# A change to a kernel

A Trainium2 kernel in raw Bass. Each change is traced through the code before it is run; then its result is given, and at the end why.

## The inputs

From the reference program:

~~~python
D_MODEL = 1024
BATCH = 1
SEQ = 512
DEPTH = 1
D_MIX = D_MODEL
D_HGRN = D_MIX // 2
N_HGRN_HEADS = 4
HGRN_HEAD_DIM = D_HGRN // N_HGRN_HEADS
D_CONV = D_MIX - D_HGRN
N_CONV_GROUPS = 8
CONV_WIDTH = 31
D_FF = 2816
CHUNK = 64
ALPHA = (2.0 * DEPTH) ** 0.25
BETA = (8.0 * DEPTH) ** -0.25
LN_EPS = 1e-5
RMS_EPS = 1e-6
D_IN = 4 * D_HGRN + 2 * D_CONV
_first_inputs = first_inputs
_narrow_inputs = first_inputs
D_MIX_2 = D_MODEL
GM_HEADS = 8
GM_WIDTH = D_MIX_2 // 2
GM_HEAD_DIM = GM_WIDTH // GM_HEADS
GM_CHUNK = 128
DN_HEADS = 4
DN_WIDTH = D_MIX_2 - GM_WIDTH
DN_HEAD_DIM = DN_WIDTH // DN_HEADS
DN_CHUNK = 64
CONV_K = 4
COL_GM = 0
COL_Q = COL_GM + 2 * GM_WIDTH
COL_K = COL_Q + DN_WIDTH
COL_V = COL_K + DN_WIDTH
COL_Z = COL_V + DN_WIDTH
COL_A = COL_Z + DN_WIDTH
COL_B = COL_A + DN_HEADS
D_IN_2 = COL_B + DN_HEADS
PEER_HEADS = 8
N_KEYS = 128
N_EXPERTS = N_KEYS * N_KEYS
PEER_QUERY_DIM = 256
PEER_HALF = PEER_QUERY_DIM // 2
PEER_TOPK = 16
PEER_BLOCK = 128
def setup_inputs(seed=0):
    out = dict(first_inputs(seed))
    for name, value in second_inputs(seed + 1).items():
        if name != "x":
            out[name + "_2"] = value
    for name, value in third_inputs(seed + 2).items():
        if name != "x":
            out[name + "_3"] = value
    return out
def setup_inputs(seed=0):
    import zlib
    import numpy as np
    out = dict(_drawn_inputs(seed))
    spreads = {}
    factors = {'norm1_w_2': 3.101,
     'meta_tokens_3': 3.191,
     'norm1_w_3': 8.0,
     'ret_norm_w_3': 6.246,
     'conv_b_3': 54.947,
     'dt_bias_3': 7.789,
     'a_log_3': 8.0,
     'd_skip_3': 39.491,
     'ssd_norm_w_3': 35.536,
     'norm2_w_3': 14.357,
     'norm2_w_2': 4.016,
     'peer_u_2': 2.917}
    for name, (base, spread) in spreads.items():
        noise = np.random.default_rng([zlib.crc32(name.encode()), seed]).standard_normal(out[name].shape)
        drawn = base * np.exp(spread * noise) if base else spread * noise
        out[name] = jnp.asarray(drawn.astype(out[name].dtype))
    for name, factor in factors.items():
        out[name] = (out[name] * factor).astype(out[name].dtype)
    return out
~~~

## The kernel

This version passes the check below. Parts that the changes do not touch are left out, as marked.

~~~python
import math
from contextlib import ExitStack
import concourse.bass as bass
from concourse import mybir
F32 = mybir.dt.float32
F32R = mybir.dt.float32r
BF16 = mybir.dt.bfloat16
I32 = mybir.dt.int32
U32 = mybir.dt.uint32
ACT = mybir.ActivationFunctionType
ALU = mybir.AluOpType
AX = mybir.AxisListType
P = 128
# ... lines 14 to 16 left out
DB = D // P
# ... lines 18 to 26 left out
    def sems(self, ctx, *names):
        self.n += 1
        new = [self.nc.alloc_semaphore(f"{name}_{self.n}") for name in names]
        self.used += new
        return new
# ... lines 32 to 35 left out
    def sb(self, ctx, name, shape, dt=F32):
        self.n += 1
        before = self.at
# ... lines 39 to 46 left out
    def sb_right(self, ctx, name, shape, dt=F32):
# ... lines 48 to 55 left out
    def __init__(self, p, ctx, name, shape, lined=True):
# ... lines 57 to 70 left out
class Rows(Parts):
# ... lines 72 to 74 left out
class Section(Parts):
    def __init__(self, parts, a, b):
        self.hi, self.lo = parts.hi[:, a:b, :], parts.lo[:, a:b, :]
class Tally:
    def __init__(self, p, squares, slot=0):
        self.p, self.squares, self.total, self.scratch = p, squares, p.tally[:, slot, :], p.tally[:, 1 - slot, :]
        self.updated, self.added = p.sems(None, "updated", "added")
        if squares:
            (self.squared,) = p.sems(None, "squared")
        p.nc.gpsimd.memset(self.total, 0.0).then_inc(self.added, 1)
    def take(self, dve, x, n):
        nc = self.p.nc
        dve.wait_ge(self.updated, n + 1)
        dve.wait_ge(self.added, n + 1)
        if self.squares:
            nc.vector.tensor_tensor(self.scratch, at_block(x, n), at_block(x, n), ALU.mult).then_inc(self.squared, 1)
            dve.wait_ge(self.squared, n + 1)
# ... lines 92 to 97 stand in the diff
        self.updated, self.added, self.apart, self.squared, self.collected = p.sems(
            None, "updated", "added", "apart", "squared", "collected")
    def place(self, ctx):
        self.tiles = self.p.sb(ctx, "apart", [P, 2, T])
    def act_out(self, act, i, j, n, psum, bank_free):
        if 1 <= n < DB - 1:
            act.wait_ge(self.apart, n)
            self.p.nc.scalar.activation(self.tiles[:, n % 2, :], self.tiles[:, n % 2, :], ACT.Square).then_inc(self.squared, 1)
    def collect(self, dve, n):
        nc = self.p.nc
        dve.wait_ge(self.squared, n)
# ... lines 109 to 113 left out
    def take(self, dve, x, n):
        nc = self.p.nc
        dve.wait_ge(self.updated, n + 1)
        if n == 0:
            nc.vector.tensor_copy(self.total, x[:, 0, :]).then_inc(self.added, 1)
            return
        if n < DB - 1:
            nc.vector.tensor_tensor(self.tiles[:, n % 2, :], x[:, n, :], x[:, 0, :], ALU.subtract).then_inc(self.apart, 1)
        dve.wait_ge(self.added, n)
        nc.vector.tensor_tensor(self.total, self.total, x[:, n, :], ALU.add).then_inc(self.added, 1)
        if n >= 2:
            self.collect(dve, n - 1)
# ... lines 126 to 132 stand in the diff
    def tensor(self, pe):
        pass
    def scalar(self, act):
        for k in range(self.kb):
            if self.arrived is not None:
                act.wait_ge(self.arrived[k], 16)
            self.p.nc.scalar.activation(self.parts.hi[:, k, :], self.src[:, k, :], ACT.Copy).then_inc(self.hi_ready, 1)
    def vector(self, dve, first_weights=None, second_weights=None):
        if first_weights is not None:
            first_weights()
            second_weights()
# ... lines 144 to 150 stand in the diff
        self.sums = p.ps(ctx, "sums", [P, 512])
        self.hi_ready, self.lo_ready, self.eps_set, self.summed, self.rooted, self.rstd_ready = p.sems(
            ctx, "hi_ready", "lo_ready", "eps_set", "summed", "rooted", "rstd_ready")
    def tensor(self, pe):
        self.p.nc.tensor.matmul(self.sums[:], self.p.ones, self.tally.total, start=True, stop=True).then_inc(self.summed, 1)
    def scalar(self, act):
        nc = self.p.nc
        for k in range(self.kb):
            nc.scalar.activation(self.parts.hi[:, k, :], self.src[:, k, :], ACT.Copy, scale=self.gain[:, k:k + 1]) \
# ... lines 160 to 164 left out
        nc.scalar.activation(self.rstd, self.sums[:], ACT.Sqrt, bias=self.eps_col[:, 0:1], scale=1.0 / (self.kb * P)) \
            .then_inc(self.rooted, 1)
    def vector(self, dve, first_weights, second_weights):
# ... lines 168 to 170 left out
        for k in range(self.kb):
            dve.wait_ge(self.hi_ready, k + 1)
            nc.vector.scalar_tensor_tensor(out=self.parts.lo[:, k, :], in0=self.src[:, k, :], scalar=self.gain[:, k:k + 1],
                                           in1=self.parts.hi[:, k, :].bitcast(F32), op0=ALU.mult, op1=ALU.subtract) \
                .then_inc(self.lo_ready, 1)
        second_weights()
# ... lines 177 to 183 stand in the diff
        self.gain, self.bias, self.center, self.func = gain, bias, center, func
        self.parts, self.first, self.after = parts, first, after
        self.tally, self.lo_from = tally, lo_from
        self.sums_of = 1 if tally is not None and not center else kb
# ... lines 188 to 193 left out
        self.sums = p.ps(ctx, "sums", [P, 2 if center else 1, halves, 512])[:] if sums is None else sums
        if root_in_bank:
            self.rstd = self.sums[:, 1 if center else 0, 0, 0:width]
# ... lines 197 to 202 left out
        if center:
            self.mean_ready, self.centered = p.sems(ctx, "mean_ready", "centered")
# ... lines 205 to 213 left out
    def total(self, s):
        n = self.spans[0][1]
        return self.sums[:, s, 0, 0:n] if len(self.spans) == 1 else self.sums[:, s, :, 0:n]
# ... lines 217 to 219 left out
    def tensor(self, pe):
        nc, kb = self.p.nc, self.kb
        if self.center and self.tally is not None:
            nc.tensor.matmul(self.total(0), self.p.ones, self.tally.total, start=True, stop=True).then_inc(self.mean_ready, 1)
# ... lines 224 to 230 left out
        if self.sums_of == 1:
            nc.tensor.matmul(self.total(0), self.p.ones, self.tally.total, start=True, stop=True).then_inc(self.sq_used, 1)
# ... lines 233 to 239 left out
    def scalar(self, act):
        nc, kb, center = self.p.nc, self.kb, self.center
        act.wait_ge(self.eps_set, 1)
        nc.scalar.activation(self.eps_col[:, 1:2], self.eps_col[:, 0:1], ACT.Sqrt)
        for k in range(kb if self.sums_of == kb else 0):
            if center:
                act.wait_ge(self.centered, k + 1)
# ... lines 247 to 253 left out
        nc.scalar.activation(self.halved(self.rstd), self.total(1 if center else 0), ACT.Sqrt, bias=self.eps_col[:, 0:1],
                             scale=1.0 / (kb * P)).then_inc(self.rms_ready, 1)
# ... lines 256 to 267 left out
    def vector(self, dve, first_weights=None, second_weights=None):
        nc, kb = self.p.nc, self.kb
        lag = 3 if self.dst is not None else min(2, self.slots - 1)
        nc.vector.memset(self.eps_col[:, 0:1], self.eps).then_inc(self.eps_set, 1)
        if self.center:
            dve.wait_ge(self.mean_ready, 1)
            for k in range(kb):
                nc.vector.scalar_tensor_tensor(out=self.halved(self.dst[:, k, :]), in0=self.total(0), scalar=-1.0 / (kb * P),
                                               in1=self.halved(self.src[:, k, :]), op0=ALU.mult, op1=ALU.add) \
                    .then_inc(self.centered, 1)
        if first_weights is not None and self.sums_of == kb:
            first_weights()
            second_weights()
# ... lines 281 to 285 left out
        x = self.dst if self.center else self.src
        for k in range(kb + lag):
# ... lines 288 to 292 left out
            if self.parts is not None and k >= lag:
                dve.wait_ge(self.hi_ready, k - lag + 1)
                self.parts.rest(nc, (slice(None), k - lag, slice(self.first, self.first + self.width)), self.out(k - lag)) \
                    .then_inc(self.lo_ready, 1)
        dve.wait_ge(self.scaled, kb)
# ... lines 298 to 307 stand in the diff
        pe.wait_ge(self.negative, 1)
        pe.wait_ge(self.squared, 1)
        nc.tensor.matmul(self.total(1), self.minus[:, 0:P], self.within, start=True, stop=False)
        pe.wait_ge(self.joined, 1)
        nc.tensor.matmul(self.total(1), self.p.ones, m.squares, start=False, stop=False)
        pe.wait_ge(self.squared, 3)
        nc.tensor.matmul(self.total(1), self.p.ones, self.between, start=False, stop=True).then_inc(self.sq_used, 1)
    def scalar(self, act):
        nc = self.p.nc
        act.wait_ge(self.eps_set, 1)
        nc.scalar.activation(self.eps_col[:, 1:2], self.eps_col[:, 0:1], ACT.Sqrt)
# ... lines 319 to 330 stand in the diff
                                       op0=ALU.mult, op1=ALU.add).then_inc(self.deviated, 1)
        nc.vector.tensor_tensor(self.last, x[:, DB - 1, :], x[:, 0, :], ALU.subtract).then_inc(self.deviated, 1)
        dve.wait_ge(self.mean_ready, 1)
        nc.vector.scalar_tensor_tensor(out=self.between, in0=self.total(0), scalar=-1.0 / P, in1=m.total,
                                       op0=ALU.mult, op1=ALU.add).then_inc(self.deviated, 1)
# ... lines 336 to 366 stand in the diff
        self.both = p.sb(ctx, "both_gains", [P, DB])
        self.scale = p.sb(ctx, "scale", [P, 2, T])
        self.eps = p.sb(ctx, "eps", [P, 2])
        self.warm = p.sb(ctx, "warm", [P, 1])
# ... lines 371 to 381 left out
    def scalar(self, act):
        nc = self.p.nc
        for n in range(2 * DB):
            k = 2 * (n // 4) + n % 2
            gain = self.gain1[:, k:k + 1] if n % 4 >= 2 else 1.0
            nc.scalar.activation(self.squares[:, n, :], self.x[:, k, :], ACT.Square, scale=gain).then_inc(self.sq_ready, 1)
# ... lines 388 to 398 left out
    def vector(self, dve, first_weights, second_weights):
# ... lines 400 to 408 left out
        nc.vector.tensor_scalar(self.scale[:, 0, :], self.sums[:, 0, :], RMS_EPS, None, ALU.mult).then_inc(self.renewed, 1)
        dve.wait_ge(self.renewed, 1)
        nc.vector.tensor_tensor(self.scale[:, 0, :], self.scale[:, 0, :], self.sums[:, 1, :], ALU.add).then_inc(self.merged, 1)
        first_weights()
        dve.wait_ge(self.rooted, 1)
        nc.vector.reciprocal(self.scale[:, 0, :], self.scale[:, 0, :]).then_inc(self.inverted, 1)
        dve.wait_ge(self.inverted, 1)
        dve.wait_ge(self.prepared, 3)
        for k in range(DB + 2):
            if k < DB:
                nc.vector.scalar_tensor_tensor(out=self.squares[:, k, :], in0=self.x[:, k, :], scalar=self.both[:, k:k + 1],
                                               in1=self.scale[:, 0, :], op0=ALU.mult, op1=ALU.mult).then_inc(self.scaled, 1)
# ... lines 421 to 424 left out
        second_weights()
        dve.wait_ge(self.scaled, DB)
    def renew(self, dve, n):
        nc = self.p.nc
        if n == 1:
            dve.wait_ge(self.rooted, 2)
            nc.vector.reciprocal(self.scale[:, 1, :], self.scale[:, 1, :]).then_inc(self.inverted, 1)
            dve.wait_ge(self.inverted, 2)
        if 2 <= n < DB + 2:
            k = n - 2
            nc.vector.scalar_tensor_tensor(out=self.x[:, k, :], in0=self.x[:, k, :], scalar=self.gain1[:, k:k + 1],
# ... lines 436 to 442 stand in the diff
    def tensor(self, pe):
        pass
    def scalar(self, act):
        nc, n = self.p.nc, self.width
        nc.scalar.activation(self.dst.hi[:, :, 0:n], self.src.hi[:].bitcast(F32), ACT.Copy).then_inc(self.hi_placed, 1)
# ... lines 448 to 454 stand in the diff
    def tensor(self, pe):
        pass
    def scalar(self, act):
# ... lines 458 to 464 stand in the diff
        pe.wait_ge(self.landed, 16 * self.count)
    def scalar(self, act):
        act.wait_ge(self.landed, 16 * self.count)
    def vector(self, dve):
        dve.wait_ge(self.landed, 16 * self.count)
def run(p, stages):
    with ExitStack() as ctx:
        block = ctx.enter_context(p.nc.Block())
        @block.tensor
        def _(pe):
            for stage in stages:
                stage.tensor(pe)
        @block.scalar
        def _(act):
            for stage in stages:
                stage.scalar(act)
        @block.vector
        def _(dve):
            for stage in stages:
                stage.vector(dve)
def linear(p, name, w, kb, nb, x, act_out=None, dve_out=None, width=T, x_from=0, slots=RING,
# ... lines 486 to 493 left out
    with ExitStack() as ctx:
# ... lines 495 to 512 left out
        front = [] if stages is None else stages(ctx)
        w_parts = Parts(p, ctx, "w", [P, 2, kg, P])
        banks = p.ps(ctx, "banks", [P, lot, len(halves), 512])
        block = ctx.enter_context(nc.Block())
# ... lines 517 to 533 left out
        def _(pe):
            def body(i, first):
                for u in range(units):
# ... lines 537 to 540 left out
                    for k in range(kg):
                        if front and first and j == 0:
                            pe.wait_ge(front[-1].lo_ready, g * kg + k + 1)
# ... lines 544 to 553 left out
            for stage in front:
                stage.tensor(pe)
            if front:
                body(0, True)
            if unrolled:
                for i in range(1 if front else 0, bodies):
                    body(i, False)
                    if tensor_beside is not None:
                        tensor_beside(pe, i)
# ... lines 563 to 568 stand in the diff
                act.sem_inc(bank_free[j], 1)
            for stage in front:
                stage.scalar(act)
            def evict(i):
                for j in range(lot):
# ... lines 574 to 584 left out
        def _(dve):
# ... lines 586 to 607 left out
            def second_weights():
                if m == 1:
                    split_block(0, 1)
# ... lines 611 to 628 left out
def projections(p, x, w, spans, lot, act_out, dve_out, stages, also, banks=None, pe_beside=None):
    nc, nb = p.nc, len(spans)
    with ExitStack() as ctx:
# ... lines 632 to 649 left out
        front = stages(ctx, banks)
        w_parts = Parts(p, ctx, "w", [P, 2, DB, P])
        block = ctx.enter_context(nc.Block())
        @block.sync
        def _(sp):
            for n in range(nb - RING):
                sp.wait_ge(w_ready, n + 1)
                fetch(n + RING)
        @block.tensor
        def _(pe):
            for stage in front:
                stage.tensor(pe)
            for n in range(nb):
# ... lines 663 to 665 left out
                for k in range(DB):
                    if n == 0:
                        pe.wait_ge(front[-1].lo_ready, k + 1)
                    for part, (a, b) in enumerate(w_parts.products(x)):
                        for s, (c, width) in enumerate(halves(n)):
                            last = nc.tensor.matmul(banks[:, n % lot, s, 0:width], a[:, n % 2, k, :], b[:, k, c:c + width],
                                                    start=(k == 0 and part == 0), stop=(k == DB - 1 and part == 2))
# ... lines 673 to 678 stand in the diff
                stage.scalar(act)
            for n in range(nb):
                act.wait_ge(units_done, n + 1)
                act_out(act, n, n % lot, psum(n), bank_free[n % lot])
        @block.vector
        def _(dve):
# ... lines 685 to 691 left out
            for stage in front[:-1]:
                stage.vector(dve)
            front[-1].vector(dve, lambda: split(0), lambda: split(1))
# ... lines 695 to 705 left out
def residual_out(p, x, gate, tally=None):
    def out(dve, i, j, n, psum, bank_free):
# ... lines 708 to 712 left out
        ins.then_inc(tally.updated, 1)
# ... lines 714 to 716 left out
def swiglu_up(p, w, x, hidden, stages, also):
    nc = p.nc
    with ExitStack() as ctx:
# ... lines 720 to 727 left out
        def dve_out(dve, i, j, n, psum, bank_free):
# ... lines 729 to 738 left out
            nc.vector.tensor_tensor(at_block(hidden.lo, pair), product[:, t, :],
                                    at_block(hidden.hi, pair).bitcast(F32), ALU.subtract).then_inc(lo_written, 1)
# ... lines 741 to 846 left out
        def ffn(w1, w2, prepare, tally, fetch_x=None, beside=None):
# ... lines 848 to 908 left out
def hgrn_and_conv(p, proj, mix, norm_g, conv_b, lb_l0, lb_l1, upad, consts, masks, keep):
# ... lines 910 to 913 left out
    with ExitStack() as ctx:
# ... lines 915 to 924 left out
        def diagonals(act, first, last):
            for n in range(first, last):
# ... lines 927 to 929 left out
                nc.scalar.activation(diag[:, n % 2, :], p.ident, ACT.Copy, scale=consts[:, cb_, j:j + 1]).then_inc(diag_ready, 1)
# ... lines 931 to 936 left out
        with ExitStack() as c2:
# ... lines 938 to 941 left out
            def _(pe):
                convolve(pe, 0, 14)
            @block.vector
            def _(dve):
                nc.vector.tensor_tensor(lb[:, 2, :], lb_l0, lb_l1, ALU.subtract).then_inc(lb_diff, 1)
                dve.wait_ge(lb_set, 2)
                for h in range(H):
                    nc.vector.tensor_scalar(f[:, h * T:h * T + T], f[:, h * T:h * T + T], lb[:, 1, h:h + 1],
                                            lb[:, 0, h:h + 1], ALU.mult, ALU.add).then_inc(f_ready, 1)
                dve.wait_ge(log_ready, 1)
                nc.vector.tensor_tensor_scan(b[:], keep[:], decay[:, 0, :], 0.0, ALU.mult, ALU.add) \
                    .then_inc(b_ready, 1)
                nc.vector.tensor_scalar(f, f, -1.0, 1.0, ALU.mult, ALU.add).then_inc(k_ready, 1)
                dve.wait_ge(b_ready, 1)
                dve.wait_ge(k_ready, 1)
            @block.scalar
            def _(act):
                act.wait_ge(lb_diff, 1)
                nc.scalar.activation(lb[:, 0, :], lb[:, 2, :], ACT.Sigmoid).then_inc(lb_set, 1)
                nc.scalar.activation(lb[:, 1, :], lb[:, 2, :], ACT.Sigmoid, scale=-1.0).then_inc(lb_set, 1)
                diagonals(act, 0, 4)
                act.wait_ge(f_ready, H)
                nc.scalar.activation(decay[:, 0, :], f, ACT.Ln).then_inc(log_ready, 1)
                diagonals(act, 4, 14)
# ... lines 966 to 970 left out
        with ExitStack() as c2:
# ... lines 972 to 977 left out
            def _(dve):
                d0 = decay[:, 0, :].rearrange("p (n t) -> p n t", t=P)
                nc.vector.tensor_tensor(d0, over(b3[:, :, P - 1:P], [P, NT, P]), b3, ALU.subtract).then_inc(rel, 1)
                dve.wait_ge(rel_exp, 1)
                nc.vector.tensor_tensor(kd[:, 0, :], k, decay[:, 0, :], ALU.mult).then_inc(k_dec, 1)
                for g in range(8):
                    dve.wait_ge(transposed, g + 1)
                    dst = v_rows if g < 4 else k_rows
                    nc.vector.tensor_copy(dst[:, 4 * (g % 4):4 * (g % 4) + 4, :], banks[:, g % 4]).then_inc(taken, 1)
                dve.wait_ge(taken, 8)
            @block.gpsimd
            def _(pool):
                nc.gpsimd.memset(scores[:], 0.0).then_inc(zeroed, 1)
                pool.wait_ge(zeroed, 1)
            @block.scalar
            def _(act):
                diagonals(act, 14, 18)
                act.wait_ge(rel, 1)
                nc.scalar.activation(decay[:, 0, :], decay[:, 0, :], ACT.Exp).then_inc(rel_exp, 1)
                diagonals(act, 18, TAPS)
            @block.tensor
            def _(pe):
                for g in range(8):
                    if g == 4:
                        convolve(pe, 14, TAPS)
                    if g >= 4:
                        pe.wait_ge(k_dec, 1)
                        pe.wait_ge(taken, g - 3)
                    src = v_raw if g < 4 else kd[:, 0, :]
                    for j in range(4):
                        c = (4 * (g % 4) + j) * P
                        last = nc.tensor.transpose(banks[:, g % 4, j, :], src[:, c:c + P], p.ident)
                    last.then_inc(transposed, 1)
        with ExitStack() as c2:
# ... lines 1012 to 1020 left out
            def _(pool):
                for l in range(LEVELS):
                    pool.wait_ge(decay_ready, l + 1)
                    if l >= 2:
                        pool.wait_ge(scored, H * l)
                    nc.gpsimd.tensor_tensor(half_runs(kd[:, l % 2, :], l, 0), half_runs(k, l, 0), half_runs(decay[:, l % 2, :], l, 0),
                                            ALU.mult).then_inc(k_ready, 1)
            @block.vector
            def _(dve):
                def distance(l):
# ... lines 1031 to 1037 left out
                    nc.vector.tensor_tensor(out[:, :, 0, :], mid, runs[:, :, 0, :], ALU.subtract).then_inc(dist_ready, 1)
                    nc.vector.tensor_tensor(out[:, :, 1, :], runs[:, :, 1, :], mid, ALU.subtract).then_inc(dist_ready, 1)
# ... lines 1040 to 1098 left out
            def _(act):
                nc.scalar.activation(eb, b[:], ACT.Exp).then_inc(b_exp, 1)
                norm_rows.warm(act)
                for h in range(H):
                    act.wait_ge(o_ready, h + 1)
                    nc.scalar.activation(sq[:, h * T:h * T + T], o_ps[:, h, :], ACT.Square).then_inc(sq_ready, 1)
                norm_rows.take_root(act)
# ... lines 1106 to 1173 left out
    def __init__(self, p, ctx, nb, eps, scale, room=None, sums=None):
        self.p, self.nb, self.eps, self.scale = p, nb, eps, scale
# ... lines 1176 to 1231 left out
        block = ctx.enter_context(nc.Block())
        @block.scalar
        def _(act):
            norm_.warm(act)
            for b in range(nb):
                nc.scalar.activation(sq[:, b, :], o[:, b, :], ACT.Square).then_inc(sq_ready, 1)
            norm_.take_root(act)
        @block.tensor
        def _(pe):
            for b in range(nb):
                pe.wait_ge(sq_ready, b + 1)
                norm_.sum(pe, b, sq[:, b, :])
            for b in range(nb):
                if b >= 4:
                    pe.wait_ge(scaled, b - 3)
                norm_.spread_to(pe, b, banks[:, b % 4, :])
        @block.vector
        def _(dve):
            norm_.prepare(dve)
            for b in range(nb):
                dve.wait_ge(sq_ready, b + 1)
                nc.vector.scalar_tensor_tensor(out=o[:, b, :], in0=o[:, b, :], scalar=gain[:, b:b + 1], in1=gate[:, b, :],
                                               op0=ALU.mult, op1=ALU.mult).then_inc(gated, 1)
            norm_.invert(dve)
            dve.wait_ge(gated, nb)
            for b in range(nb):
                dve.wait_ge(norm_.spread, b + 1)
                nc.vector.tensor_tensor(dst[:, b, :], o[:, b, :], banks[:, b % 4, :], ALU.mult).then_inc(scaled, 1)
            dve.wait_ge(scaled, nb)
def short_conv(p, ctx, dst, w, width, bias=None, w_landed=None):
# ... lines 1262 to 1272 left out
    def dve_out(dve, i, j, n, psum, bank_free):
# ... lines 1274 to 1279 left out
        for lag in range(1, DCONV):
            dve.wait_ge(tap, n * (DCONV - 1) + lag)
            nc.vector.scalar_tensor_tensor(out=acc[:, j, lag:], in0=raw[:, j, 0:width - lag],
                                           scalar=weight(DCONV - 1 - lag), in1=acc[:, j, lag:],
                                           op0=ALU.mult, op1=ALU.add) \
                .then_inc(convolved if lag == DCONV - 1 else tap, 1)
    return {"act_out": act_out, "dve_out": dve_out}
class ShortConv:
# ... lines 1288 to 1299 left out
    def vector(self, dve, n):
# ... lines 1301 to 1304 left out
        for lag in range(1, DCONV):
            dve.wait_ge(self.tap, n * (DCONV - 1) + lag)
            nc.vector.scalar_tensor_tensor(out=self.acc[:, j, lag:], in0=self.raw[:, j, 0:width - lag],
                                           scalar=self.w[:, n, DCONV - 1 - lag:DCONV - lag], in1=self.acc[:, j, lag:],
                                           op0=ALU.mult, op1=ALU.add) \
                .then_inc(self.convolved if lag == DCONV - 1 else self.tap, 1)
# ... lines 1311 to 1316 left out
        block = ctx.enter_context(nc.Block())
        @block.tensor
        def _(pe):
            for g, group in enumerate(groups):
                if g >= 4:
                    pe.wait_ge(taken, 4 * (g - 3))
                for j, (dst, src) in enumerate(group):
                    rows, cols = src.shape
                    last = nc.tensor.transpose(banks[0:cols, g % 4, j, 0:rows], src, p.ident[0:rows, 0:rows])
                last.then_inc(transposed, 1)
        @block.vector
        def _(dve):
            n = 0
            for g, group in enumerate(groups):
                dve.wait_ge(transposed, g + 1)
                for j, (dst, src) in enumerate(group):
                    rows, cols = src.shape
                    nc.vector.tensor_copy(dst, banks[0:cols, g % 4, j, 0:rows]).then_inc(taken, 1)
                    n += 1
                for _ in range(4 - len(group)):
                    dve.sem_inc(taken, 1)
                    n += 1
            dve.wait_ge(taken, n)
# ... lines 1340 to 1350 left out
            def _(dve):
                for i, (w, sc) in enumerate(((norm1, sc1), (norm2, sc2))):
                    nc.vector.scalar_tensor_tensor(out=gains[:, i, :], in0=sc, scalar=1.0, in1=w,
                                                   op0=ALU.add, op1=ALU.mult).then_inc(gain_ready, 1)
                dve.wait_ge(gain_ready, 2)
# ... lines 1356 to 1397 left out
def project_and_gate(p, x, h, mix, qkv, z, ln3, gain, shift, gm_norm, sum3, causal, conv_w, landed, steps, mixer_tables):
    nc, d = p.nc, p.dram
    V, U, QKV, Z = range(0, 4), range(4, 8), range(8, 20), range(20, 24)
    with ExitStack() as ctx:
# ... lines 1402 to 1413 left out
        evicted, prepared, squared, summed, rooted, inverted, v_scaled, turned, rows_taken, mixed, biased, gated = p.sems(
# ... lines 1415 to 1425 left out
        def pe_beside(pe, n):
            if n == U[0]:
                for b in range(4):
                    pe.wait_ge(squared, b + 1)
# ... lines 1430 to 1449 left out
        def act_out(act, n, j, psum, bank_free):
# ... lines 1451 to 1454 left out
            if n == V[3]:
                for b in range(4):
                    nc.scalar.activation(squares[:, b, :], v[:, b, :], ACT.Square).then_inc(squared, 1)
            if n == U[0]:
                act.wait_ge(prepared, 2)
                act.wait_ge(summed, 1)
                nc.scalar.activation(rstd[:], side[:, 0, :], ACT.Sqrt, bias=eps_col[:], scale=1.0 / (4 * P)).then_inc(rooted, 1)
# ... lines 1462 to 1515 left out
        self.banks, self.bank = banks, banks[2]
# ... lines 1517 to 1533 left out
        nc, H, bank = self.p.nc, HEADS2, self.bank
# ... lines 1535 to 1564 left out
        nc, H, bank = self.p.nc, HEADS2, self.bank
# ... lines 1566 to 1690 left out
        through = p.sb(ctx, "through", [P, NC, H])
# ... lines 1692 to 1703 left out
def delta_products(p, causal, qkv, beta, left, right, head_mask, grown, decayed, N, attn, v_rows, k_rows, col, through):
# ... lines 1705 to 1707 left out
    with ExitStack() as ctx:
# ... lines 1709 to 1719 left out
        block = ctx.enter_context(nc.Block())
# ... lines 1721 to 1777 left out
        def _(act):
            def only(j):
                if j >= 2:
                    act.wait_ge(dist_done, j - 1)
                nc.scalar.activation(own[:, j % 2, :], right[:], ACT.Copy, scale=head_mask[:, j:j + 1]).then_inc(own_ready, 1)
            def decline(j):
# ... lines 1784 to 1788 left out
                nc.scalar.activation(tile, dist_ps[:, j % 2], ACT.Relu, scale=-1.0).then_inc(floored, 1)
                act.wait_ge(floored, j + 1)
                nc.scalar.activation(tile, tile, ACT.Exp, scale=-1.0).then_inc(decay_ready, 1)
# ... lines 1792 to 1834 left out
def delta_inverse(p, masks, qkv, col, N, XT, k_rows, k_grown):
# ... lines 1836 to 1838 left out
    with ExitStack() as ctx:
# ... lines 1840 to 1847 left out
        block = ctx.enter_context(nc.Block())
# ... lines 1849 to 1852 left out
        def _(pool):
            for l in range(1, LEVELS):
                if l == 2:
                    pool.wait_ge(first_turned, H)
                    pool.wait_ge(begun, 2 * H)
                elif l > 2:
                    pool.wait_ge(y_ready, H * (l - 2))
                nc.gpsimd.tensor_tensor(N_l[:, l % 2], N[:], over(masks[:, l + 1:l + 2, :], [P, NT, P]),
                                        ALU.mult).then_inc(level_ready, 1)
# ... lines 1862 to 1898 left out
        def _(act):
            for j in range(H):
                for c in range(NC):
                    nc.scalar.activation(Y[:, j * NC + c, :], p.ident, ACT.Copy, scale=col[:, 0, c, j:j + 1]).then_inc(drawn, 1)
            act.wait_ge(spread, H)
            for l in range(1, LEVELS):
                columns = slice(0, HALF) if l == LAST else slice(0, P)
                for j in range(H):
                    act.wait_ge(y_ready, H * (l - 1) + j + 1)
                    nc.scalar.activation(Y[:, head(j), columns], bank_a[:, j, :, columns], ACT.Copy).then_inc(y_taken, 1)
        @block.vector
        def _(dve):
# ... lines 1911 to 1914 left out
            for j in range(H):
                dve.wait_ge(first_ready, j + 1)
                nc.vector.tensor_tensor(XT[:, head(j), :], ident, N_l[:, 0, head(j), :], ALU.subtract).then_inc(begun, 1)
            for j in range(H):
                dve.wait_ge(first_turned, j + 1)
                nc.vector.tensor_tensor(X[:, head(j), :], ident, bank_a[:, j], ALU.subtract).then_inc(begun, 1)
# ... lines 1921 to 1928 left out
            for l in range(1, LEVELS):
                n = l - 1
                for j in range(H):
                    dve.wait_ge(z_ready, H * n + j + 1)
                    if l == LAST:
                        part = XT[0:HALF, head(j), HALF:]
                        nc.vector.tensor_tensor(part, part, bank_b[0:HALF, j, :, 0:HALF], ALU.subtract).then_inc(updated, 1)
                        continue
                    nc.vector.tensor_tensor(X[:, head(j), :], X[:, head(j), :], bank_a[:, j], ALU.subtract).then_inc(updated, 1)
                    nc.vector.tensor_tensor(XT[:, head(j), :], XT[:, head(j), :], bank_b[:, j], ALU.subtract).then_inc(updated, 1)
# ... lines 1939 to 1945 left out
def delta_chain(p, qkv, beta, through, attn, v_rows, k_rows, k_grown, XT, o):
# ... lines 1947 to 1949 left out
    with ExitStack() as ctx:
        WT = p.sb(ctx, "WT", [P, NC - 1, H, P])
        vn = p.sb(ctx, "vn", [P, 2, H, P])
        S = p.sb(ctx, "S", [P, 2, H, P])
# ... lines 1954 to 1958 left out
        block = ctx.enter_context(nc.Block())
# ... lines 1960 to 2018 left out
        def _(act):
# ... lines 2020 to 2030 left out
            def weights(c):
                act.wait_ge(w_done, c)
                nc.scalar.activation(WT[:, c - 1], o_ps[:, (c - 1) % 2], ACT.Copy, scale=-1.0).then_inc(w_taken, 1)
# ... lines 2034 to 2192 left out
def experts_up(p, h2, acts, gates, picked):
# ... lines 2194 to 2228 left out
    with ExitStack() as ctx:
# ... lines 2230 to 2248 left out
        total = p.sb(ctx, "total", [P, H, 1])
# ... lines 2250 to 2264 left out
        block = ctx.enter_context(nc.Block())
# ... lines 2266 to 2355 left out
        def _(act):
# ... lines 2357 to 2375 left out
            def columns(g):
# ... lines 2377 to 2384 left out
                nc.scalar.activation(hot[:, g % HOTS], hot[:, g % HOTS], ACT.Relu, bias=1.0, scale=-1.0).then_inc(columns_ready, 1)
# ... lines 2386 to 2406 left out
        def _(dve):
# ... lines 2408 to 2439 left out
            def routing(c):
# ... lines 2441 to 2487 left out
                nc.vector.tensor_tensor(token[:, 2, :].rearrange("p (h k) -> p h k", h=H), best[:],
                                        over(best[:, :, 0:1], [P, H, K]), ALU.subtract).then_inc(dist_ready, 1)
# ... lines 2490 to 2567 left out
def experts_down(p, acts, gates, x, gate, picked, stored):
    nc, d = p.nc, p.dram
    RING3 = 3
    with ExitStack() as ctx:
# ... lines 2572 to 2582 left out
        used, gelu_ready, share_ready, cleared, joined, turned = p.sems(
# ... lines 2584 to 2596 left out
        block = ctx.enter_context(nc.Block())
        @block.sync
        def _(sp):
            for n in range(NKEYS - RING3):
                sp.wait_ge(v_ready, n + 1)
                picked.fetch_v(n + RING3)
                sp.wait_ge(multiplied, n + 1)
                if n + 2 * RING3 >= NKEYS:
                    sp.wait_ge(stored[n % RING3], 16 * len(range(n % RING3, NKEYS, RING3)))
                picked.fetch_act(acts, n + RING3)
                piece = (n + 1) % GATE_TILES
                m = (n + 1) // GATE_TILES + 1
                if n + 1 >= GATE_TILES and piece < PIECES and m < NKEYS // GATE_TILES:
                    fetch_gate_lots(m, piece)
        @block.gpsimd
        def _(pool):
            for j in range(SLOTS):
                if j >= GATHERS:
                    pool.wait_ge(used, j - GATHERS + 1)
                picked.gather(d["peer_v"].rearrange("a b n -> (a b) n"), j, j % GATHERS, gathered[j % GATHERS])
        @block.tensor
        def _(pe):
            for n in range(NKEYS):
                pe.wait_ge(v_ready, n + 1)
                pe.wait_ge(w_ready, n + 1)
                for b in range(DB):
                    for part, (a, r) in enumerate(v.products(w)):
                        last = nc.tensor.matmul(out_ps[:, b, P:T], a[:, n % 2, b * P:b * P + P], r[:, n % 2, :],
                                                start=(n == 0 and part == 0), stop=(n == NKEYS - 1 and part == 2))
                last.then_inc(tile_done, 1)
            pe.wait_ge(joined, 1)
            for b in range(DB):
                nc.tensor.transpose(out_ps[:, b, 0:P], sums[:, 0, b * P:b * P + P], p.ident).then_inc(turned, 1)
        @block.scalar
        def _(act):
            nc.scalar.activation(share[:], picked.pre[:], ACT.Gelu_apprx_tanh).then_inc(gelu_ready, 1)
            for n in range(NKEYS):
                act.wait_ge(landed[n % RING3], 16 * (n // RING3 + 1))
                if n >= 2:
                    act.wait_ge(tile_done, n - 1)
                nc.scalar.activation(v.hi[:, n % 2, :], slot(n), ACT.Copy).then_inc(v_hi_ready, 1)
                act.wait_ge(multiplied, n + 1)
                nc.scalar.activation(w.hi[:, n % 2, :], product[:, n % 2, :], ACT.Copy).then_inc(w_hi_ready, 1)
# ... lines 2640 to 2691 left out
        last = Norm(p, ctx, x, x, DB, T, RMS_EPS, gain, center=False, tally=squares)
        (stored,) = p.sems(ctx, "stored")
        block = ctx.enter_context(nc.Block())
        @block.tensor
        def _(pe):
            last.tensor(pe)
        @block.scalar
        def _(act):
            last.scalar(act)
        @block.vector
        def _(dve):
            last.vector(dve)
        @block.sync
        def _(sp):
            for k in range(DB):
                sp.wait_ge(last.scaled, k + 1)
                sp.dma_start(out[:, k, :], x[:, k, :]).then_inc(stored, 16)
            sp.wait_ge(stored, 16 * DB)
# ... lines 2710 to 2743 left out
def relu_square_up(p, w, x, hidden, tally, stages):
    nc = p.nc
    with ExitStack() as ctx:
        relu_done, squared, rounded = p.sems(ctx, "relu_done", "squared", "rounded")
# ... lines 2748 to 2787 left out
        NT3, S = len(TILES3), SSD_HEADS
# ... lines 2789 to 2792 left out
        self.through = p.sb(ctx, "through", [P, NT3, S])
    def place(self, ctx, small_room, row_room, side):
        p, NT3, S = self.p, len(TILES3), SSD_HEADS
# ... lines 2796 to 2822 left out
        nc, S, NT3, side, ident = self.p.nc, SSD_HEADS, len(TILES3), self.side, self.p.ident
# ... lines 2824 to 2854 left out
        nc, S, side = self.p.nc, SSD_HEADS, self.side
# ... lines 2856 to 2887 left out
        nc, p, S, NT3, side = self.p.nc, self.p, SSD_HEADS, len(TILES3), self.side
# ... lines 2889 to 3053 left out
            def _(dve):
                dve.wait_ge(decay_landed, 32)
                for n, (h, i) in enumerate(jobs):
                    rows = TILES3[i][1]
                    dve.wait_ge(scored, n + 1)
                    if n >= 4:
                        dve.wait_ge(summed, n - 3)
                    table = decay0[:, h, :] if i == 0 else decay[:, h, 0:T - span(i)]
                    nc.vector.tensor_tensor(prob[0:rows, n % 4, span(i):T], s_ps[0:rows, n % 4, span(i):T], table,
                                            ALU.mult).then_inc(weighted, 1)
            @block.scalar
            def _(act):
                for h in range(H):
                    act.wait_ge(summed, (h + 1) * nt)
                    nc.scalar.activation(o[:, h, :], o_ps[:, h % 2, :], ACT.Copy).then_inc(taken, 1)
                act.wait_ge(taken, H)
def ssd(p, hn, dst, conv_b, d_skip, gain, before, steps):
    nc, d = p.nc, p.dram
    G, R, S, W = SSD_GROUPS, SSD_HEADS // SSD_GROUPS, SSD_HEADS, 64
    NT3 = len(TILES3)
    DI = S * W
    with ExitStack() as ctx:
# ... lines 3076 to 3087 left out
        left, right, mask, dt, col, through = steps.left, steps.right, steps.mask, steps.dt, steps.col, steps.through
# ... lines 3089 to 3105 left out
        rows_stepped, step, turned, turn_taken, cb_done, cb_taken, own_ready, dist_done, dist_taken, decayed, weighted, y_done, off_done, \
            combined, ended_ready, kv_done, state_ready, out_turned, out_taken, gated, squared, summed, rooted, scaled = p.sems(
# ... lines 3108 to 3110 left out
        block = ctx.enter_context(nc.Block())
# ... lines 3112 to 3117 left out
        def _(pool):
            pool.wait_ge(turn_taken, 8)
            for c in (3, 0, 1, 2):
                if c < 3:
                    pool.wait_ge(ended_ready, c + 2)
                nc.gpsimd.tensor_tensor(by_head(x_rows[:, c, :]), by_head(x_rows[:, c, :]),
                                        over(dt[:, 1 + c, :].unsqueeze(2), [P, S, W]), ALU.mult).then_inc(rows_stepped, 1)
# ... lines 3125 to 3298 left out
        def _(dve):
# ... lines 3300 to 3350 left out
            def scale(g):
# ... lines 3352 to 3480 left out
        p.tally = p.sb(ctx, "tally", [P, 2, T])
# ... lines 3482 to 3512 left out
~~~

## The check

Each version is built for the chip and then run in the instruction-level simulator with its race detector on. The run must end, and the outputs must be finite and agree with the reference within bounds. A version can fail by a data race, a semaphore race, a deadlock, NaN or inf, wrong values, a read of memory that it has not written, or a refusal by the build. The simulator fills memory that was never written with NaN and refuses most reads of bytes that still belong to an earlier tile.

## Change 1, to the kernel above

~~~diff
--- before.py
+++ after.py
@@ -92,6 +92,9 @@
             nc.vector.tensor_tensor(self.total, self.total, self.scratch, ALU.add).then_inc(self.added, 1)
         else:
             nc.vector.tensor_tensor(self.total, self.total, at_block(x, n), ALU.add).then_inc(self.added, 1)
+class Stage:
+    def gpsimd(self, pool):
+        pass
 class Moments:
     def __init__(self, p):
         self.p, self.total, self.squares = p, p.tally[:, 0, :], p.tally[:, 1, :]
@@ -126,7 +129,7 @@
         if n == DB - 1:
             dve.wait_ge(self.added, DB)
             dve.wait_ge(self.collected, DB - 2)
-class Split:
+class Split(Stage):
     def __init__(self, p, ctx, src, parts, kb, arrived=None):
         self.p, self.src, self.parts, self.kb, self.arrived = p, src, parts, kb, arrived
         self.hi_ready, self.lo_ready = p.sems(ctx, "hi_ready", "lo_ready")
@@ -144,7 +147,7 @@
         for k in range(self.kb):
             dve.wait_ge(self.hi_ready, k + 1)
             self.parts.rest(self.p.nc, (slice(None), k, slice(None)), self.src[:, k, :]).then_inc(self.lo_ready, 1)
-class RootSplit:
+class RootSplit(Stage):
     def __init__(self, p, ctx, src, parts, kb, gain, tally, rstd):
         self.p, self.src, self.parts, self.kb, self.gain, self.tally, self.rstd = p, src, parts, kb, gain, tally, rstd
         self.eps_col = p.sb(ctx, "eps_col", [P, 2])
@@ -177,7 +180,7 @@
         dve.wait_ge(self.rooted, 1)
         nc.vector.reciprocal(self.rstd, self.rstd).then_inc(self.rstd_ready, 1)
         dve.wait_ge(self.rstd_ready, 1)
-class Norm:
+class Norm(Stage):
     def __init__(self, p, ctx, src, dst, kb, width, eps, gain, bias=None, center=True, func=ACT.Identity,
                  parts=None, first=0, after=None, squares=None, rstd=None, root_in_bank=False, tally=None, lo_ready=None, lo_from=0, sums=None):
         self.p, self.src, self.kb, self.width, self.eps = p, src, kb, width, eps
@@ -298,10 +301,13 @@
         if first_weights is not None and self.sums_of == 1:
             second_weights()
 class LayerNorm(Norm):
+    OWN = 3
     def __init__(self, p, ctx, x, eps, gain, bias, moments, room, parts=None, rstd=None, sums=None):
         Norm.__init__(self, p, ctx, x, x, DB, T, eps, gain, bias, parts=parts, squares=room, rstd=rstd, sums=sums, tally=moments)
         self.within, self.between, self.last, self.minus = (self.sq[:, i, :] for i in range(4))
-        self.deviated, self.squared, self.joined, self.negative = p.sems(ctx, "deviated", "squared", "joined", "negative")
+        self.deviated, self.squared, self.joined, self.negative, self.mean_kept, self.moved = p.sems(
+            ctx, "deviated", "squared", "joined", "negative", "mean_kept", "moved")
+        self.mean = self.last
     def tensor(self, pe):
         nc, m = self.p.nc, self.tally
         nc.tensor.matmul(self.total(0), self.p.ones, m.total, start=True, stop=True).then_inc(self.mean_ready, 1)
@@ -319,12 +325,14 @@
         for n, (tile, scale) in enumerate(((self.within, DB ** -0.5), (self.last, 1.0), (self.between, DB ** -0.5))):
             act.wait_ge(self.deviated, n + 1)
             nc.scalar.activation(tile, tile, ACT.Square, scale=scale).then_inc(self.squared, 1)
+        act.wait_ge(self.joined, 1)
+        nc.scalar.activation(self.mean, self.total(0), ACT.Copy, scale=1.0 / (DB * P)).then_inc(self.mean_kept, 1)
         act.wait_ge(self.sq_used, 1)
         nc.scalar.activation(self.rstd, self.total(1), ACT.Sqrt, bias=self.eps_col[:, 0:1], scale=1.0 / (DB * P)) \
             .then_inc(self.rms_ready, 1)
         self.shift_and_split(act)
     def vector(self, dve, first_weights=None, second_weights=None):
-        nc, x, m, lag, ahead = self.p.nc, self.src, self.tally, 3, 4
+        nc, x, m, lag = self.p.nc, self.src, self.tally, 2
         nc.vector.memset(self.eps_col[:, 0:1], self.eps).then_inc(self.eps_set, 1)
         nc.vector.memset(self.minus[:, 0:P], -1.0).then_inc(self.negative, 1)
         nc.vector.scalar_tensor_tensor(out=self.within, in0=x[:, 0, :], scalar=-float(DB), in1=m.total,
@@ -336,31 +344,34 @@
         dve.wait_ge(self.squared, 2)
         nc.vector.tensor_tensor(m.squares, m.squares, self.last, ALU.add).then_inc(self.joined, 1)
         dve.wait_ge(self.deviated, 3)
-        def center(k):
-            nc.vector.scalar_tensor_tensor(out=x[:, k, :], in0=self.total(0), scalar=-1.0 / (DB * P), in1=x[:, k, :],
-                                           op0=ALU.mult, op1=ALU.add).then_inc(self.centered, 1)
-        for k in range(ahead):
-            center(k)
         if first_weights is not None:
             first_weights()
+        dve.wait_ge(self.mean_kept, 1)
+        for k in range(self.OWN):
+            nc.vector.tensor_tensor(x[:, k, :], x[:, k, :], self.mean, ALU.subtract).then_inc(self.centered, 1)
         dve.wait_ge(self.rms_ready, 1)
         nc.vector.reciprocal(self.rstd, self.rstd).then_inc(self.rstd_ready, 1)
         dve.wait_ge(self.rstd_ready, 1)
         for k in range(DB + lag):
             if k < DB:
-                dve.wait_ge(self.centered, k + 1)
+                if k < self.OWN:
+                    dve.wait_ge(self.centered, k + 1)
+                else:
+                    dve.wait_ge(self.moved, k - self.OWN + 1)
                 nc.vector.scalar_tensor_tensor(out=self.out(k), in0=x[:, k, :], scalar=self.gain[:, k:k + 1],
                                                in1=self.rstd, op0=ALU.mult, op1=ALU.mult).then_inc(self.scaled, 1)
-                if k + ahead < DB:
-                    center(k + ahead)
-            if k == 1 and second_weights is not None:
-                second_weights()
             if self.parts is not None and k >= lag:
                 dve.wait_ge(self.hi_ready, k - lag + 1)
                 self.parts.rest(nc, (slice(None), k - lag, slice(self.first, self.first + self.width)), self.out(k - lag)) \
                     .then_inc(self.lo_ready, 1)
+            if k == lag and second_weights is not None:
+                second_weights()
         dve.wait_ge(self.scaled, DB)
-class TwiceNormed:
+    def gpsimd(self, pool):
+        pool.wait_ge(self.mean_kept, 1)
+        for k in range(self.OWN, DB):
+            self.p.nc.gpsimd.tensor_tensor(self.src[:, k, :], self.src[:, k, :], self.mean, ALU.subtract).then_inc(self.moved, 1)
+class TwiceNormed(Stage):
     def __init__(self, p, ctx, x, parts, first, gain1, gain2, squares, sums):
         self.p, self.x, self.parts, self.first, self.gain1 = p, x, parts, first, gain1
         self.squares, self.sums = squares, sums
@@ -436,7 +447,7 @@
                                            in1=self.scale[:, 1, :], op0=ALU.mult, op1=ALU.mult).then_inc(self.renewed, 1)
         if n == DB + 2:
             dve.wait_ge(self.renewed, DB + 1)
-class Placed:
+class Placed(Stage):
     def __init__(self, p, ctx, src, dst, width):
         self.p, self.src, self.dst, self.width = p, src, dst, width
         self.hi_placed, self.lo_placed = p.sems(ctx, "hi_placed", "lo_placed")
@@ -448,7 +459,7 @@
         nc.scalar.activation(self.dst.lo[:, :, 0:n], self.src.lo[:].bitcast(F32), ACT.Copy).then_inc(self.lo_placed, 1)
     def vector(self, dve):
         pass
-class SiluOf:
+class SiluOf(Stage):
     def __init__(self, p, ctx, src, dst):
         self.p, self.src, self.dst = p, src, dst
         (self.done,) = p.sems(ctx, "silu_done")
@@ -458,7 +469,7 @@
         self.p.nc.scalar.activation(self.dst[:], self.src, ACT.Silu).then_inc(self.done, 1)
     def vector(self, dve):
         dve.wait_ge(self.done, 1)
-class Landed:
+class Landed(Stage):
     def __init__(self, landed, count):
         self.landed, self.count = landed, count
     def tensor(self, pe):
@@ -563,6 +574,10 @@
             elif bodies > 1 or not front:
                 with pe.Fori(1 if front else 0, bodies) as i:
                     body(i, False)
+        @block.gpsimd
+        def _(pool):
+            for stage in front:
+                stage.gpsimd(pool)
         @block.scalar
         def _(act):
             for j in range(lot):
@@ -673,6 +688,10 @@
                 last.then_inc(units_done, 1)
                 if pe_beside is not None:
                     pe_beside(pe, n)
+        @block.gpsimd
+        def _(pool):
+            for stage in front:
+                stage.gpsimd(pool)
         @block.scalar
         def _(act):
             for stage in front:
~~~

### Trace

1. Hunks in order.
- A base class `Stage` with an empty `gpsimd`; `Split`, `RootSplit`, `Norm`, `TwiceNormed`, `Placed`, `SiluOf`, `Landed` inherit it.
- `LayerNorm.__init__`: `OWN = 3`, semaphores `mean_kept` and `moved`, and `self.mean = self.last`, which is `sq[:, 2, :]`.
- `LayerNorm.scalar`: a wait on `joined`, then a Copy of `total(0)` scaled by 1/(DB*P) into `mean`.
- `LayerNorm.vector`: `lag` 3 to 2, `ahead` and `center` removed, blocks 0..2 centred from `mean`, waits on `moved` for 3..7, `second_weights` moved from k = 1 to k = 2.
- `LayerNorm.gpsimd`: centres blocks 3..7 of `x`.
- `linear` and `projections`: a GpSimd program that calls each front stage. `run` is unchanged.

2. The buffer behind `mean`. DVE writes `last` (`deviated` 2). ACT waits `deviated` 2 and squares it in place (`squared` 2). DVE waits `squared` 2 and reads it in `m.squares + self.last` (`joined` 1). Could ACT overwrite it before that read? The new Copy follows `act.wait_ge(self.joined, 1)`. Could PE still read it? Its printed operands are `m.total`, `minus`, `within`, `m.squares`, `ones` and `between`, so `last` is not among them. ACT's own earlier write to `last` is ordered through `squared` 2 and `joined` 1. The overwrite is closed.

3. The PSUM read. ACT now reads `total(0)`. PE wrote it with `mean_ready`; DVE waits `mean_ready`, computes `between` and sets `deviated` 3; ACT's third trip waits `deviated` 3. So ACT's read follows both the PE write and DVE's only remaining read of that bank. Can it meet a DVE read on the same bank? The old `center` reads are gone, and the new subtracts read SBUF. PE may be writing `total(1)` meanwhile; with the allocated `[P, 2, halves, 512]` fp32, index 0 and index 1 are at least one 2 KiB bank apart. The Trainium skill's PSUM page makes a collision a matter of the same bank and quadrant. For a caller's `sums` the shape is unprinted, but DVE's old `center` read `total(0)` in the same window without waiting for `sq_used`. A layout that shared a bank would already have had two engines on it.

4. A cycle between ACT, DVE and PE? ACT waits `joined`, which needs `squared` 2, already issued by ACT before the wait. `sq_used` needs `negative`, `squared` 1, `joined`, `squared` 3: all issued without needing `mean_kept`. DVE runs `first_weights()` after `deviated` 3 and before `mean_kept`; formerly it also lay between `deviated` 3 and `rms_ready`. ACT's two new lines before `rms_ready` depend only on DVE work that precedes `first_weights`. No new cycle there.

5. GpSimd's accesses. It waits `mean_kept` 1, then for k = 3, 4, 5, 6, 7 reads `x[:, k]` and `mean` and writes `x[:, k]`, raising `moved` to 5. All operands are SBUF fp32 of [128, 512], and this elementwise `tensor_tensor` with `ALU.subtract` is legal on that engine. DVE read block 7 for `last` (`deviated` 2) and block 0 for `within` and `last`; ACT had waited `deviated` 3 before `mean_kept`, so those reads are finished. The skill's GPSIMD page warns that consecutive Pool instructions are no barrier between cores, but here each block is disjoint and no instruction reads another's output. The first Pool read of `mean` waits on ACT's completion. Ordered.

6. DVE loop by hand, DB = 8, lag 2. Before it, `centered` reaches 3, and the subtracts over x[0..2] follow `dve.wait_ge(self.deviated, 3)` and `mean_kept`.
- k = 0: waits `centered` 1, scales, `scaled` 1.
- k = 2: waits `centered` 3, `scaled` 3, then `hi_ready` 1 and `rest` of block 0, then `second_weights`.
- k = 3: `moved` 1; the index `k - OWN + 1` gives 1, Pool's first increment, for block 3.
- k = 7: `moved` 5, block 7.
- k = 8, 9: only `rest` of blocks 6 and 7.
Counts agree: 3 + 5 = 8 blocks, and `scaled` ends at 8.

7. Can the shorter lag deadlock at `hi_ready`? At k = 2 DVE has already issued `scaled` 3 and needs `hi_ready` 1. `shift_and_split` is left out. `Norm.vector` uses `min(2, self.slots - 1)` when it has no destination, so a lag of at most 2 is used on that path; whether ACT's helper runs ahead more with a destination is unprinted. A stall needs `hi` of block 0 to demand `scaled` 4, a run-ahead of three blocks. Nothing printed shows that, and the point stays a small residue.

8. Moving `second_weights` after `rest(0)`. It splits the second weight slot. PE's first group needs the first slot and `lo_ready`; DVE waits at that point only for `hi_ready` 1, from ACT, whose printed work before the helper needs only `sq_used` and earlier increments. No dependence on the second weights appears in the printed lines.

9. Does `mean` survive until its last reader? Readers are DVE blocks 0..2 and Pool blocks 3..7. Could a following stage reuse the room? DVE reaches `scaled` 8 only after `moved` 5. PE's first complete group in the front path waits `lo_ready` for all blocks, so an eviction cannot precede Pool's reads. A following `Norm` in the same front issues its ACT squares after `LayerNorm.scalar`, whose helper presumably consumes every `scaled`; its body is unprinted. If that Norm uses the same room, this is where the ordering rests.

10. Is the Pool program always issued? `linear` and `projections` now call it. `run` does not, so a LayerNorm passed to `run` would leave DVE at `moved` 1 forever. Its call sites are left out. The guards `first_weights is not None` also fit `front[:-1]`, where `stage.vector(dve)` is called bare, so they do not by themselves imply `run`. In `linear` and `projections` an empty front or only plain stages gives an empty Pool body; `run` already permits an empty PE body through stages whose `tensor` is `pass`. A stage class outside the seven would fail by attribute; none with `tensor`, `scalar` and `vector` in this form is printed without the base.

11. Values. The old form was x − total(0)/(DB*P); the new one stores that same mean in fp32 and subtracts. Copy with a scale is used elsewhere in the kernel. Rounding can differ at most in the last bits. SBUF does not grow; two semaphores are added per LayerNorm.

12. Weighing. No printed access is left unordered. The riskiest new access is Pool's in-place centring of x[3..7], closed before by `mean_kept` and after by `dve.wait_ge(self.moved, k - self.OWN + 1)`. The reuse of `last` is closed by the wait on `joined`. The residues are hidden: the callers of `run`, and ACT's run-ahead in `shift_and_split`. A pass is the forecast, and a hang would be the likeliest failure.

Verdict before the run: it passes the check (chance of passing: 84 in 100).

### Result

The version passed the check. It also gave the right result on a Trainium2 chip.

## Why change 1 passed

A near version failed with a data race:

~~~text
PsumBankConflict: PSUM bank conflict (core 0): Activation READ(sums_65) and the earlier DVE READ(sums_65) both use PSUM bank 0, partitions 0-31, and nothing orders them: the earlier instruction is DVE instruction #274 and engine Activation is only synchronized with DVE instructions through #271.
[cut]
~~~

From that version to this one:

~~~diff
--- before.py
+++ after.py
@@ -345,9 +345,9 @@
         nc.vector.tensor_tensor(m.squares, m.squares, self.last, ALU.add).then_inc(self.joined, 1)
         dve.wait_ge(self.deviated, 3)
-        for k in range(self.OWN):
-            nc.vector.scalar_tensor_tensor(out=x[:, k, :], in0=self.total(0), scalar=-1.0 / (DB * P), in1=x[:, k, :],
-                                           op0=ALU.mult, op1=ALU.add).then_inc(self.centered, 1)
         if first_weights is not None:
             first_weights()
+        dve.wait_ge(self.mean_kept, 1)
+        for k in range(self.OWN):
+            nc.vector.tensor_tensor(x[:, k, :], x[:, k, :], self.mean, ALU.subtract).then_inc(self.centered, 1)
         dve.wait_ge(self.rms_ready, 1)
         nc.vector.reciprocal(self.rstd, self.rstd).then_inc(self.rstd_ready, 1)
~~~

The weakest place is ACT's new read of the mean bank: `nc.scalar.activation(self.mean, self.total(0), ACT.Copy, ...)`. DVE also reads `total(0)`, and the skill's PSUM page says two engines in one bank and quadrant collide even when both only read.

In this version DVE's only printed read of it in `LayerNorm.vector` is the one making `between`, which raises `deviated` to 3. ACT's third loop trip waits for that count, so the Copy follows. Afterwards DVE waits `mean_kept` and subtracts `self.mean`, which lies in SBUF.

The near version instead centred the first `OWN` = 3 blocks from `self.total(0)` straight after `dve.wait_ge(self.deviated, 3)`. The last DVE increment that ACT waits for before its Copy is `joined`, raised before those three instructions. The message fits: ACT is ordered through DVE #271, likely the `joined` addition, while the conflicting read is #274, likely the third centring, three instructions later. Both reads are of `sums_65`, bank 0, partitions 0-31.

The rule is on the skill page, and the message applies it. The mean in `last` is safe because `joined` marks DVE's read of the old contents as finished. Pool's centring starts after `mean_kept`, and DVE waits `moved` 1 to 5 for blocks 3 to 7.

The trace in hindsight. Step 3 decided it: it noted that "the old `center` reads are gone" and that `deviated` 3 puts ACT's Copy after DVE's remaining read. The near version's message shows that this removal, or an order between those reads and the Copy, was needed. Step 2 rightly closed the reuse of `last`, and step 6's count of 3 + 5 = 8 holds.

Steps 7, 9 and 10 rested on left-out lines: the body of `shift_and_split`, the room of a later stage, and the callers of `run`. The simulator pass settles for this build that no stage hung on `hi_ready` or `moved` and that no reuse raced. Step 3's remark on a caller's `sums` was an inference from the older code; no bank conflict was reported in this version, and the chip gave the right result.

To carry over. When a change gives a second engine a read of a PSUM bank, list every read of that bank by the first engine, including those after the semaphore waited on: two reads in one bank and quadrant also need an order.
